# A change to a kernel

A Trainium2 kernel in Tile. Each change is traced through the code before it is run; then its result is given, and at the end why.

## The inputs

From the reference program:

~~~python
D_MODEL = 1024
BATCH = 1
SEQ = 1024
DEPTH = 1
MIX_WIDTH = D_MODEL
SSM_WIDTH = MIX_WIDTH // 2
CONV_WIDTH = MIX_WIDTH - SSM_WIDTH
SSM_GROUP = 16
SSM_N_GROUPS = SSM_WIDTH // SSM_GROUP
SSM_STATE = 64
CONV_HEAD_DIM = 64
CONV_N_HEADS = CONV_WIDTH // CONV_HEAD_DIM
CONV_K = 3
DT_MIN = 0.001
DT_MAX = 0.1
EPS = 1e-6
IN_COLS = 2 * SSM_WIDTH + 4 * CONV_WIDTH
kernel_name = "hybrid_s5_shortconv_parallel_heads"
_drawn_inputs = setup_inputs
def setup_inputs(seed: int = 0) -> dict:
    key = jax.random.key(seed)
    ks = jax.random.split(key, 20)
    f32 = jnp.float32
    x = jax.random.normal(ks[0], (BATCH, SEQ, D_MODEL), f32)
    norm_gain = 1.0 + 0.02 * jax.random.normal(ks[1], (DEPTH, D_MODEL), f32)
    w_in = jax.random.normal(ks[2], (DEPTH, D_MODEL, IN_COLS), f32) * D_MODEL ** -0.5
    n = jnp.arange(SSM_STATE, dtype=f32)
    ssm_a_re = -0.5 + 0.01 * jax.random.normal(ks[3], (DEPTH, SSM_N_GROUPS, SSM_STATE), f32)
    ssm_a_im = math.pi * n + 0.01 * jax.random.normal(ks[4], (DEPTH, SSM_N_GROUPS, SSM_STATE), f32)
    ssm_log_dt = jax.random.uniform(ks[5], (DEPTH, SSM_N_GROUPS), f32,
                                    math.log(DT_MIN), math.log(DT_MAX))
    bscale = (2.0 * SSM_GROUP) ** -0.5
    ssm_b_re = jax.random.normal(ks[6], (DEPTH, SSM_N_GROUPS, SSM_STATE, SSM_GROUP), f32) * bscale
    ssm_b_im = jax.random.normal(ks[7], (DEPTH, SSM_N_GROUPS, SSM_STATE, SSM_GROUP), f32) * bscale
    cscale = (2.0 * SSM_STATE) ** -0.5
    ssm_c_re = jax.random.normal(ks[8], (DEPTH, SSM_N_GROUPS, SSM_GROUP, SSM_STATE), f32) * cscale
    ssm_c_im = jax.random.normal(ks[9], (DEPTH, SSM_N_GROUPS, SSM_GROUP, SSM_STATE), f32) * cscale
    ssm_d = 1.0 + 0.1 * jax.random.normal(ks[10], (DEPTH, SSM_N_GROUPS, SSM_GROUP), f32)
    w_glu = jax.random.normal(ks[11], (DEPTH, SSM_WIDTH, SSM_WIDTH), f32) * SSM_WIDTH ** -0.5
    b_glu = 0.01 * jax.random.normal(ks[12], (DEPTH, SSM_WIDTH), f32)
    conv_w = jax.random.normal(ks[13], (DEPTH, CONV_K, CONV_WIDTH), f32) * CONV_K ** -0.5
    w_out = jax.random.normal(ks[14], (DEPTH, MIX_WIDTH, D_MODEL), f32) * MIX_WIDTH ** -0.5
    final_norm_gain = 1.0 + 0.02 * jax.random.normal(ks[15], (D_MODEL,), f32)
    return {"x": x, "norm_gain": norm_gain, "w_in": w_in,
            "ssm_a_re": ssm_a_re, "ssm_a_im": ssm_a_im, "ssm_log_dt": ssm_log_dt,
            "ssm_b_re": ssm_b_re, "ssm_b_im": ssm_b_im,
            "ssm_c_re": ssm_c_re, "ssm_c_im": ssm_c_im, "ssm_d": ssm_d,
            "w_glu": w_glu, "b_glu": b_glu, "conv_w": conv_w, "w_out": w_out,
            "final_norm_gain": final_norm_gain}
def setup_inputs(seed=0):
    import zlib
    import numpy as np
    out = dict(_drawn_inputs(seed))
    spreads = {}
    factors = {'norm_gain': 3.255,
     'ssm_a_re': 64.0,
     'ssm_a_im': 47.432,
     'ssm_log_dt': 48.88,
     'ssm_b_re': 64.0,
     'ssm_b_im': 64.0,
     'ssm_c_re': 64.0,
     'ssm_c_im': 64.0,
     'ssm_d': 3.412,
     'b_glu': 200.0,
     'final_norm_gain': 23.222}
    for name, (base, spread) in spreads.items():
        noise = np.random.default_rng([zlib.crc32(name.encode()), seed]).standard_normal(out[name].shape)
        drawn = base * np.exp(spread * noise) if base else spread * noise
        out[name] = __import__('jax').numpy.asarray(drawn.astype(out[name].dtype))
    for name, factor in factors.items():
        out[name] = (out[name] * factor).astype(out[name].dtype)
    return out
~~~

## The kernel

This version passes the check below.

~~~python
import itertools
import math
from contextlib import ExitStack
import concourse.bass as bass
import concourse.tile as tile
from concourse import mybir
from concourse._compat import with_exitstack
from concourse.masks import make_identity
F32 = mybir.dt.float32
F32R = mybir.dt.float32r
I32 = mybir.dt.int32
AF = mybir.ActivationFunctionType
ALU = mybir.AluOpType
MUL, ADD, SUB = ALU.mult, ALU.add, ALU.subtract
PSUM = bass.MemoryType.PSUM
DRAM = bass.MemoryType.DRAM
P = 128
D = 1024
L = 1024
T = 8
C = L // T
KT = D // P
NB = 4
G = 8
NG = 32
H = 16
S = 64
EPS = 1e-6
WARM = 34
ORDER = ("p0 0 1 m0 q0 i0 2 p1 3 4 o0 5 m1 q1 i1 6 p2 7 8 o1 z0 m2 q2 i2 9 p3 z1 10 o2 z2 m3 q3 i3 11 z3 12 13 o3 14 z4 15 "
         "z6 z5 z7")
MAGIC = 12582912.0
LOG2E = 1.4426950408889634
def _bits(v, n):
    m, e = math.frexp(v)
    return math.ldexp(round(m * (1 << n)), e - n)
def _parts(v, n, count):
    out = []
    for _ in range(count - 1):
        p = _bits(v, n)
        out.append(p)
        v -= p
    out.append(v)
    return out
@with_exitstack
def hybrid_kernel(ctx: ExitStack, tc, x, norm_gain, w_in, a_re, a_im, log_dt, b_re, b_im,
                  c_re, c_im, d_skip, w_glu, b_glu, conv_w, w_out, final_gain, out):
    nc = tc.nc
    V, A, Q, PE = nc.vector, nc.scalar, nc.gpsimd, nc.tensor
    const = ctx.enter_context(tc.tile_pool(name="const", bufs=1))
    big = ctx.enter_context(tc.tile_pool(name="big", bufs=1))
    wst = ctx.enter_context(tc.tile_pool(name="wst", bufs=2))
    dram = ctx.enter_context(tc.tile_pool(name="dram", bufs=1, space=DRAM))
    pmm = ctx.enter_context(tc.tile_pool(name="pmm", bufs=4, space=PSUM))
    psm = ctx.enter_context(tc.tile_pool(name="psm", bufs=4, space=PSUM))
    x_ci = x[0].rearrange("(c i) d -> c i d", i=T)
    out_ci = out[0].rearrange("(c i) d -> c i d", i=T)
    w_in_k = w_in[0].rearrange("(k p) n -> p k n", p=P)
    ident = const.tile([P, P], F32, name="ident")
    make_identity(nc, ident)
    sgn = const.tile([P, 1], F32, name="sgn")
    V.memset(sgn[0:S], 1.0)
    V.memset(sgn[S:P], -1.0)
    nsgn = const.tile([P, 1], F32, name="nsgn")
    V.memset(nsgn[0:S], -1.0)
    V.memset(nsgn[S:P], 1.0)
    xh = [big.tile([P, KT, 512], F32R, tag=f"xh{k}", name=f"xh{k}") for k in range(2)]
    xl = [big.tile([P, KT, 512], F32R, tag=f"xl{k}", name=f"xl{k}") for k in range(2)]
    def rsqrt_steps(parts):
        vh, y, t = (const.tile([P, 1], F32, tag=f"rs_{q}", name=f"{q}_{rsqrt_steps.n}", bufs=4) for q in ("vh", "y", "t"))
        rsqrt_steps.n += 1
        ops = [lambda: V.tensor_scalar(vh, parts[0], 0.5 / D, 0.5 * EPS, MUL, ADD)]
        for part in parts[1:]:
            ops.append(lambda part=part: V.scalar_tensor_tensor(vh, part, 0.5 / D, vh, MUL, ADD))
        ops.append(lambda: V.tensor_scalar(y.bitcast(I32), vh.bitcast(I32), -0.5, 1593268703.0, MUL, ADD))
        for _ in range(3):
            ops.append(lambda: V.scalar_tensor_tensor(t, y, vh, y, MUL, MUL))
            ops.append(lambda: V.scalar_tensor_tensor(y, t, 1.5, y, SUB, MUL, reverse0=True))
        return ops, y
    rsqrt_steps.n = 0
    def split(hi, lo, src, eng=None):
        A.copy(hi, src)
        (eng or V).tensor_tensor(lo, src, hi.bitcast(F32), SUB)
    def load_raw(c0, nm):
        wr = wst.tile([P, KT, P], F32, tag="wr", name=f"wr{nm}", bufs=2)
        nc.sync.dma_start(wr, w_in_k[:, :, c0:c0 + P])
        return wr
    def split_w(wr, nm, perm=False):
        wh = wst.tile([P, KT, P], F32R, tag="wh", name=f"wh{nm}", bufs=3)
        wl = wst.tile([P, KT, P], F32R, tag="wl", name=f"wl{nm}", bufs=3)
        if perm:
            hv, lv = (w.rearrange("p k (h g) -> p k h g", g=G) for w in (wh, wl))
            split(hv, lv, wr.rearrange("p k (g h) -> p k h g", h=H))
        else:
            split(wh, wl, wr)
        return wh, wl
    def load_w(c0, nm, perm=False):
        with tc.high_priority():
            return split_w(load_raw(c0, nm), nm, perm)
    cvp = tc.alloc_tile_pool(name="cvp", bufs=1, side="right")
    pst = tc.alloc_tile_pool(name="pstage", bufs=1, side="right")
    xw = tc.alloc_tile_pool(name="xw", bufs=1, side="right")
    par = tc.alloc_tile_pool(name="par", bufs=1)
    xpool = tc.alloc_tile_pool(name="xstage", bufs=8)
    cb = big.tile([2 * NG, 3 * S * H], F32, tag="cy", name="cb")
    cb = cb.rearrange("g (r p h) -> g r p h", h=H, r=3)
    craw = pst.tile([NG, 2, H, S], F32, name="craw")
    lam_r = pst.tile([NG, 2, 2, S], F32, name="lam_r")
    ldt = pst.tile([P, NG], F32, name="ldt")
    d_r = pst.tile([NG, H], F32, name="d_r")
    rows = pst.tile([12, P], F32, name="rows")
    rowb = pst.tile([NB, P], F32, name="rowb")
    g1r = pst.tile([KT, P], F32, name="g1r")
    g1 = const.tile([P, KT], F32, name="g1")
    x_t = [xpool.tile([P, D], F32, tag="x", name=f"x{i}") for i in range(T)]
    def halves(i):
        return (slice(0, D // 2), slice(D // 2, D)) if i < 2 else (slice(0, D),)
    def load_x(i):
        for c in halves(i):
            nc.sync.dma_start(x_t[i][:, c], x_ci[:, i, c])
    raw = []
    load_x(0)
    nc.sync.dma_start(g1r, norm_gain[0].rearrange("(k p) -> k p", p=P))
    for i in (1, "w", "w", 2, 3, 4, "w", 5, 6, 7):
        if i == "w":
            raw.append(load_raw(len(raw) * P, f"u{len(raw)}"))
        else:
            load_x(i)
    for d in range(2):
        nc.sync.dma_start(lam_r[:, 0, d, :], a_re[0])
        nc.sync.dma_start(lam_r[:, 1, d, :], a_im[0])
    nc.sync.dma_start(ldt, log_dt[0].partition_broadcast(P))
    nc.sync.dma_start(d_r, d_skip[0])
    nc.sync.dma_start(rows, conv_w[0].rearrange("k (b p) -> (k b) p", p=P))
    nc.sync.dma_start(rowb, b_glu[0].rearrange("(b p) -> b p", p=P))
    rowp = pst.tile([NB, P], F32, name="rowp")
    Q.tensor_copy(rowp.rearrange("b (h g) -> b h g", g=G), rowb.rearrange("b (g h) -> b h g", h=H))
    nc.sync.dma_start(craw[:, 0], c_re[0])
    nc.sync.dma_start(craw[:, 1], c_im[0])
    for k, src in enumerate((b_re, b_im, b_re)):
        nc.sync.dma_start(cb[NG:2 * NG, k], src[0])
        A.copy(cb[0:NG, k], craw[:, k % 2].rearrange("g h p -> g p h"))
    pw = pmm.tile([P, P], F32, tag="mm", name="ps_warm")
    for n in range(WARM):
        PE.transpose(pw, ident, ident)
    ps = pmm.tile([P, KT], F32, tag="mm", name="ps_g1")
    PE.transpose(ps, g1r, ident[0:KT, 0:KT])
    V.tensor_copy(g1, ps)
    sums = {}
    def square(i):
        ss = const.tile([P, 2], F32, tag="ss", name=f"ss{i}", bufs=4)
        sq = big.tile([P, D], F32, tag="ys2", name=f"sq{i}")
        sums[i] = []
        for k, c in enumerate(halves(i)):
            A.activation(sq[:, c], x_t[i][:, c], AF.Square, accum_out=ss[:, k:k + 1])
            sums[i].append(ss[:, k:k + 1])
    def norm(*tiles):
        todo = [rsqrt_steps(sums[i]) for i in tiles]
        for ops in itertools.zip_longest(*[ops for ops, _ in todo]):
            for op in filter(None, ops):
                op()
        for i, (_, r) in zip(tiles, todo):
            if i == 0:
                A.activation(x_t[i], x_t[i], AF.Copy, scale=r)
            else:
                cut = D // 2 if i in (1, 2) else D
                for c in range(0, D, cut):
                    V.tensor_scalar_mul(x_t[i][:, c:c + cut], x_t[i][:, c:c + cut], r)
    def turn(pair):
        pss = [psm.tile([P, 2, 2, P], F32, tag="sm", name=f"ps_x{pair}{q}") for q in range(4)]
        for j in range(2):
            for kt in range(KT):
                PE.transpose(pss[kt // 2][:, kt % 2, j], x_t[2 * pair + j][:, kt * P:(kt + 1) * P], ident)
        return pss
    def gain(pair, pss):
        n = slice(pair % 2 * 256, pair % 2 * 256 + 256)
        for kt in range(KT):
            ps = pss[kt // 2][:, kt % 2].rearrange("p a b -> p (a b)")
            if pair == 0 and kt // 2 % 2:
                V.tensor_scalar_mul(xh[0][:, kt, n], ps, g1[:, kt:kt + 1])
            else:
                A.activation(xh[pair // 2][:, kt, n], ps, AF.Copy, scale=g1[:, kt:kt + 1])
        for kt in range(KT):
            ps, hs = pss[kt // 2][:, kt % 2].rearrange("p a b -> p (a b)"), xh[pair // 2][:, kt, n]
            V.scalar_tensor_tensor(xl[pair // 2][:, kt, n], ps, g1[:, kt:kt + 1], hs.bitcast(F32), MUL, SUB)
    def product(w, half, ps, what, n=slice(0, 512), last=False):
        a, b = {"h": (w[0], xh), "l": (w[1], xh), "x": (w[0], xl)}[what]
        for kt in range(KT):
            PE.matmul(ps[:, n], a[:, kt], b[half][:, kt, n], start=what == "h" and kt == 0, stop=last and kt == KT - 1)
    def project(w, half, nm):
        ps = pmm.tile([P, 512], F32, tag="mm", name=f"mm_{nm}{half}")
        for what in "hxl":
            product(w, half, ps, what, last=what == "l")
        return ps
    uscr = dram.tile([NB, T, P, C], F32, name="uscr")
    yscr = dram.tile([NB, T, P, C], F32, name="yscr")
    zscr = dram.tile([NB, P, L], F32, name="zscr")
    def keep_u(b, half, ps):
        us = xw.tile([P, 4, C], F32, tag="us", name=f"us{b}{half}", bufs=2)
        A.copy(us, ps.rearrange("p (j c) -> p j c", c=C))
        nc.sync.dma_start(uscr[b].rearrange("j q c -> q j c")[:, 4 * half:4 * half + 4], us)
    cw = const.tile([P, 12], F32, name="cw")
    bg = const.tile([P, NB], F32, name="bg")
    lam = par.tile([P, 2, NG], F32, name="lam")
    c1 = par.tile([P, NG, H], F32, name="c1")
    c2 = par.tile([P, NG, H], F32, name="c2")
    b1 = pst.tile([P, NG, H], F32, name="b1")
    b2 = pst.tile([P, NG, H], F32, name="b2")
    dT = par.tile([H, NG], F32, name="dT")
    def transpose_params(part):
        if part == 0:
            ps = psm.tile([P, 2, NG], F32, tag="sm", name="ps_lam")
            for k in range(2):
                PE.transpose(ps[:, k], lam_r[:, k].rearrange("g d p -> g (d p)"), ident[0:NG, 0:NG])
            A.copy(lam, ps)
            ps = psm.tile([P, 16 + NG], F32, tag="sm", name="ps_rows")
            PE.transpose(ps[:, 0:12], rows, ident[0:12, 0:12])
            PE.transpose(ps[:, 12:16], rowp, ident[0:NB, 0:NB])
            PE.transpose(ps[0:H, 16:16 + NG], d_r, ident[0:NG, 0:NG])
            A.copy(cw, ps[:, 0:12])
            A.copy(bg, ps[:, 12:16])
            A.copy(dT, ps[0:H, 16:16 + NG])
            return
        off = part - 1
        for q in range(2):
            hs = slice(q * 8, q * 8 + 8)
            ps = psm.tile([P, 8, 2 * NG], F32, tag="sm", name=f"ps_cb{off}{q}")
            for h in range(8):
                PE.transpose(ps[:, h], cb[:, off:off + 2, :, 8 * q + h].rearrange("g r p -> g (r p)"), ident[0:2 * NG, 0:2 * NG])
            for dst, lo, scale in ((b2 if off else b1, NG, nsgn if off else 1.0), (c2 if off else c1, 0, -1.0 if off else sgn)):
                A.activation(dst[:, :, hs], ps[:, :, lo:lo + NG].rearrange("p h g -> p g h"), AF.Copy, scale=scale)
    uw, ups, turned = {}, {}, {}
    with tc.manual_schedule(engines={mybir.EngineType.PE, mybir.EngineType.Activation, mybir.EngineType.DVE}):
        for what in ("s0 s1 n0 n1 w0 t0 w1 g0 u00h u00l u10h u00x. s2 s3 w2 n23 u10x u10l. s4 t1 u20h u20x u20l. "
                     "g1 s5 n45 s6 s7 n67 u01h u01l u11h u11l u21h u21l t2 u01x. g2 k00 u11x. k10 u21x. k20 "
                     "u02h u02l u12h u12l u22h p0 t3 g3 u22l u02x. u12x. u22x. p1 p2 "
                     "u03h u03l u13h u13l u23h u23l u03x. k01 u13x. k11 u23x. k21").split():
            n = [int(v) for v in what[1:] if v.isdigit()]
            if what[0] == "s":
                square(n[0])
            elif what[0] == "w":
                uw[n[0]] = split_w(raw[n[0]], f"u{n[0]}", True)
            elif what[0] == "n":
                norm(*n)
            elif what[0] == "t":
                turned[n[0]] = turn(n[0])
            elif what[0] == "g":
                gain(n[0], turned[n[0]])
            elif what[0] == "p":
                transpose_params(n[0])
            elif what[0] == "u":
                b, quarter = n
                if quarter % 2 == 0 and what[3] == "h":
                    ups[b] = pmm.tile([P, 512], F32, tag="mm", name=f"mm_u{b}{quarter // 2}")
                product(uw[b], quarter // 2, ups[b], what[3], slice(quarter % 2 * 256, quarter % 2 * 256 + 256), what[-1] == ".")
            else:
                keep_u(n[0], n[1], ups[n[0]])
    xpool.release()
    w = load_w(3 * P, "u3", True)
    for half in range(2):
        keep_u(3, half, project(w, half, "u3"))
    xw.release()
    are, aim = lam[:, 0], lam[:, 1]
    sh = [P, NG]
    def small(nm):
        return par.tile(sh, F32, tag=nm, name=nm)
    def exp(dst, src, nm):
        t = [small(f"e{k}") for k in range(5)]
        xc, k0, r, p, k1 = t
        V.tensor_scalar(xc, src, -160.0, 160.0, ALU.max, ALU.min)
        V.tensor_scalar(k0, xc, LOG2E, MAGIC, MUL, ADD)
        V.tensor_scalar(k0, k0, MAGIC, None, SUB)
        hi, lo = _parts(math.log(2.0), 14, 2)
        V.scalar_tensor_tensor(r, k0, -hi, xc, MUL, ADD)
        V.scalar_tensor_tensor(r, k0, -lo, r, MUL, ADD)
        V.tensor_scalar(p, r, 1.0 / 5040.0, None, MUL)
        for n in (720.0, 120.0, 24.0, 6.0, 2.0, 1.0):
            V.scalar_tensor_tensor(p, p, 1.0 / n, r, ADD, MUL)
        V.tensor_scalar(p, p, 1.0, None, ADD)
        V.tensor_scalar(k1, k0, 0.5, MAGIC, MUL, ADD)
        V.tensor_scalar(k1, k1, MAGIC, None, SUB)
        V.tensor_tensor(k0, k0, k1, SUB)
        V.tensor_scalar(r.bitcast(I32), k1, 127.0, 8388608.0, ADD, MUL)
        V.tensor_scalar(xc.bitcast(I32), k0, 127.0, 8388608.0, ADD, MUL)
        V.tensor_tensor(p, p, r, MUL)
        V.tensor_tensor(dst, p, xc, MUL)
    def sincos(sn, cs, th):
        k0, r, r2, k1 = (small(f"e{k}") for k in range(4))
        src = th
        for period, big_ in ((2048.0 * math.pi, True), (math.pi, False)):
            V.tensor_scalar(k0, src, 1.0 / period, MAGIC, MUL, ADD)
            V.tensor_scalar(k0, k0, MAGIC, None, SUB)
            for part in _parts(period, 11, 3):
                V.scalar_tensor_tensor(r, k0, -part, src, MUL, ADD)
                src = r
        V.tensor_scalar(k1, k0, 0.5, MAGIC, MUL, ADD)
        V.tensor_scalar(k1, k1, MAGIC, None, SUB)
        V.scalar_tensor_tensor(k1, k1, -2.0, k0, MUL, ADD)
        V.tensor_tensor(k1, k1, k1, MUL)
        V.tensor_scalar(k1, k1, -2.0, 1.0, MUL, ADD)
        V.tensor_tensor(r2, r, r, MUL)
        for dst, first in ((sn, 1), (cs, 0)):
            cf = [(-1.0) ** n / math.factorial(2 * n + first) for n in range(8)]
            V.tensor_scalar(dst, r2, cf[7], None, MUL)
            for n in range(6, 0, -1):
                V.scalar_tensor_tensor(dst, dst, cf[n], r2, ADD, MUL)
            if first:
                V.scalar_tensor_tensor(dst, dst, 1.0, r, ADD, MUL)
                V.tensor_tensor(dst, dst, k1, MUL)
            else:
                V.scalar_tensor_tensor(dst, dst, 1.0, k1, ADD, MUL)
    dt, th, mag, sn, cs = (small(n) for n in ("dt", "th", "mag", "sn", "cs"))
    exp(dt, ldt, "dt")
    V.tensor_tensor(th, are, dt, MUL)
    exp(mag, th, "mag")
    V.tensor_tensor(th, aim, dt, MUL)
    sincos(sn, cs, th)
    ap = par.tile([P, 2, NG, T + 1], F32, name="ap")
    V.memset(ap[:, 0, :, 0], 1.0)
    V.memset(ap[:, 1, :, 0], 0.0)
    V.tensor_tensor(ap[:, 0, :, 1], mag, cs, MUL)
    V.tensor_tensor(ap[:, 1, :, 1], mag, sn, MUL)
    t1 = par.tile([P, NG, 4], F32, name="t1")
    for n in (1, 2, 4):
        ar, ai = (ap[:, k, :, 1:1 + n] for k in range(2))
        br, bi = (ap[:, k, :, n:n + 1].to_broadcast([P, NG, n]) for k in range(2))
        dr, di = (ap[:, k, :, 1 + n:1 + 2 * n] for k in range(2))
        tt = t1[:, :, 0:n]
        V.tensor_tensor(dr, ar, br, MUL)
        V.tensor_tensor(tt, ai, bi, MUL)
        V.tensor_tensor(dr, dr, tt, SUB)
        V.tensor_tensor(di, ar, bi, MUL)
        V.tensor_tensor(tt, ai, br, MUL)
        V.tensor_tensor(di, di, tt, ADD)
    apr = par.tile([P, 2, NG, T], F32, name="apr")
    for n in range(T):
        Q.tensor_copy(apr[:, :, :, n], ap[:, :, :, T - 1 - n])
    den, pre, qre, qim, tm = (small(n) for n in ("e0", "e1", "qre", "qim", "e2"))
    V.tensor_tensor(den, are, are, MUL)
    V.tensor_tensor(tm, aim, aim, MUL)
    V.tensor_tensor(den, den, tm, ADD)
    V.reciprocal(den, den)
    V.tensor_scalar(pre, ap[:, 0, :, 1], 1.0, None, SUB)
    pim = ap[:, 1, :, 1]
    V.tensor_tensor(qre, pre, are, MUL)
    V.tensor_tensor(tm, pim, aim, MUL)
    V.tensor_tensor(qre, qre, tm, ADD)
    V.tensor_tensor(qre, qre, den, MUL)
    V.tensor_tensor(qim, pim, are, MUL)
    V.tensor_tensor(tm, pre, aim, MUL)
    V.tensor_tensor(qim, qim, tm, SUB)
    V.tensor_tensor(qim, qim, den, MUL)
    bb = par.tile([P, NG, H], F32, name="bb")
    bs = par.tile([P, NG, H], F32, name="bs")
    tb = pst.tile([P, NG, H], F32, name="tb")
    qr_b, qi_b = (q.unsqueeze(2).to_broadcast([P, NG, H]) for q in (qre, qim))
    V.tensor_tensor(bb, b1, qr_b, MUL)
    V.tensor_tensor(tb, b2, qi_b, MUL)
    V.tensor_tensor(bb, bb, tb, ADD)
    V.tensor_tensor(bs, b2, qr_b, MUL)
    V.tensor_tensor(tb, b1, qi_b, MUL)
    V.tensor_tensor(bs, bs, tb, SUB)
    rho = small("rho")
    V.tensor_tensor(rho, mag, mag, MUL)
    V.tensor_tensor(rho, rho, rho, MUL)
    V.tensor_tensor(rho, rho, rho, MUL)
    rot = pst.tile([P, 2, 7, NG], F32, name="rot")
    for n in range(9):
        c_, s_ = (cs, sn) if n < 3 else (rot[:, 0, n - 3], rot[:, 1, n - 3])
        oc, os_ = (cs, sn) if n < 2 else (rot[:, 0, n - 2], rot[:, 1, n - 2])
        V.tensor_tensor(tm, c_, c_, MUL)
        V.tensor_tensor(den, s_, s_, MUL)
        V.tensor_tensor(pre, c_, s_, MUL)
        V.tensor_tensor(oc, tm, den, SUB)
        V.tensor_scalar(os_, pre, 2.0, None, MUL)
    rotc = par.tile([P, 7, NB, 3, G // 2], F32, name="rotc")
    for k, (src, scale) in enumerate(((0, 1.0), (1, -1.0), (1, 1.0))):
        for half in range(2):
            ps_, gs_ = slice(half * S, half * S + S), slice(half * G // 2, half * G // 2 + G // 2)
            A.activation(rotc[ps_, :, :, k], rot[ps_, src].rearrange("p n (b g) -> p n b g", g=G)[:, :, :, gs_], AF.Copy, scale=scale)
    pst.release()
    ssm = tc.alloc_tile_pool(name="ssm", bufs=1, reuse_waits="tile")
    cy = big.tile([P, NB, L], F32, tag="cy", name="cy")
    def scratch(b, nm, n):
        if b % 2:
            return ssm.tile([P, G, P], F32, tag=nm, name=f"{nm}{b}")
        return big.tile([P, G, P], F32, tag=f"ys{n}", name=f"{nm}{b}")
    toep = [ssm.tile([P, G, P], F32, name=f"tp{k}") for k in range(2)]
    for tp in toep:
        Q.memset(tp, 0.0)
    def ssm_prep(b):
        g0 = b * G
        gs = slice(g0, g0 + G)
        vv = ssm.tile([P, G, T + 1, H], F32, tag="vv", name=f"vv{b}", bufs=2)
        tv = ssm.tile([P, G, T + 1, H], F32, tag="tv", name=f"tv{b}")
        rr = ssm.tile([P, G, T, H], F32, tag="rr", name=f"rr{b}")
        tr = tv[:, :, 0:T]
        bc = [P, G, T, H]
        V.tensor_tensor(rr, bb[:, gs].unsqueeze(2).to_broadcast(bc), apr[:, 0, gs].unsqueeze(3).to_broadcast(bc), MUL)
        V.tensor_tensor(tr, bs[:, gs].unsqueeze(2).to_broadcast(bc), apr[:, 1, gs].unsqueeze(3).to_broadcast(bc), MUL)
        V.tensor_tensor(rr, rr, tr, ADD)
        bc = [P, G, T + 1, H]
        V.tensor_tensor(vv, c1[:, gs].unsqueeze(2).to_broadcast(bc), ap[:, 0, gs].unsqueeze(3).to_broadcast(bc), MUL)
        V.tensor_tensor(tv, c2[:, gs].unsqueeze(2).to_broadcast(bc), ap[:, 1, gs].unsqueeze(3).to_broadcast(bc), MUL)
        V.tensor_tensor(vv, vv, tv, ADD)
        ec = ssm.tile([P, 2, G // 2, C], F32, tag="ec", name=f"ec{b}")
        te = ssm.tile([P, 2, G // 2, C // 2], F32, tag="te", name=f"te{b}")
        V.memset(ec[:, 0, :, 0], 1.0)
        V.memset(ec[:, 1, :, 0], 0.0)
        for n in range(7):
            ln = 1 << n
            dst = ec[:, :, :, ln:2 * ln]
            for k in range(2):
                V.tensor_tensor(te[:, k, :, 0:ln], ec[:, 1 - k, :, 0:ln], rotc[:, n, b, 1 + k].unsqueeze(2).to_broadcast([P, G // 2, ln]), MUL)
            V.tensor_tensor(dst, ec[:, :, :, 0:ln], rotc[:, n, b, 0].unsqueeze(1).unsqueeze(3).to_broadcast([P, 2, G // 2, ln]), MUL)
            V.tensor_tensor(dst, dst, te[:, :, :, 0:ln], ADD)
        ee = ssm.tile([P, 2, G, C], F32, tag="ee", name=f"ee{b}")
        for half in range(2):
            for to in range(2):
                nc.sync.dma_start(ee[to * S:to * S + S, :, half * G // 2:half * G // 2 + G // 2], ec[half * S:half * S + S])
        return vv, ee, rr
    def ssm_inject(b, prep):
        vv, ee, rr = prep
        w1 = scratch(b, "w1", 3)
        for q in range(2):
            ps = psm.tile([P, 4, P], F32, tag="sm", name=f"ps_w1{b}{q}")
            for g in range(4):
                PE.transpose(ps[:, g], rr[:, 4 * q + g].rearrange("p t h -> p (t h)"), ident)
            A.copy(w1[:, 4 * q:4 * q + 4], ps)
        return w1
    def ssm_lags(b, prep):
        g0 = b * G
        gs = slice(g0, g0 + G)
        vv, ee, rr = prep
        kp = ssm.tile([H, G, T, H], F32, tag="kp", name=f"kp{b}")
        for q in range(2):
            ps = psm.tile([H, 4, P], F32, tag="sm", name=f"ps_k{b}{q}")
            for g in range(4):
                PE.matmul(ps[:, g], bb[:, g0 + 4 * q + g], vv[:, 4 * q + g, 0:T].rearrange("p t h -> p (t h)"),
                          start=True, stop=True)
            A.copy(kp[:, 4 * q:4 * q + 4], ps.rearrange("p g (t h) -> p g t h", h=H))
        dd = ssm.tile([H, G, H], F32, tag="dd", name=f"dd{b}")
        V.tensor_tensor(dd, dT[:, gs].unsqueeze(2).to_broadcast([H, G, H]),
                        ident[0:H, 0:H].unsqueeze(1).to_broadcast([H, G, H]), MUL)
        V.tensor_tensor(kp[:, :, 0], kp[:, :, 0], dd, ADD)
        tp = toep[b % 2]
        for j in range(T):
            nc.sync.dma_start(tp[H * j:H * j + H, :, H * j:P], kp.rearrange("p g t h -> p g (t h)")[:, :, 0:P - H * j])
        return tp
    def ssm_in(b, prep, w1):
        g0 = b * G
        vv, ee, rr = prep
        u2 = scratch(b, "u2", 0)
        nc.sync.dma_start(u2.rearrange("p g c -> p (g c)"), uscr[b].rearrange("j (h g) c -> (j h) (g c)", g=G))
        xa = scratch(b, "xa", 1)
        xb = scratch(b, "xb", 2)
        lo, up = slice(0, S), slice(S, P)
        for q in range(2):
            gs = slice(4 * q, 4 * q + 4)
            ps = psm.tile([P, 4, C], F32, tag="sm", name=f"ps_s{b}{q}")
            for g in range(4 * q, 4 * q + 4):
                PE.matmul(ps[:, g - 4 * q], w1[:, g], u2[:, g], start=True, stop=True)
            A.copy(xb[lo, gs], ps[up])
            A.activation(xb[up, gs], ps[lo], AF.Copy, scale=-1.0)
            V.tensor_tensor(xa[:, gs], ps, ee[:, 0, gs], MUL)
            V.tensor_tensor(xb[:, gs], xb[:, gs], ee[:, 1, gs], MUL)
            V.tensor_tensor(xa[:, gs], xa[:, gs], xb[:, gs], ADD)
            for g in range(4 * q, 4 * q + 4):
                V.tensor_tensor_scan(xa[:, g], rho[:, g0 + g:g0 + g + 1].to_broadcast([P, C]), xa[:, g], 0.0, MUL, ADD)
            A.activation(xb[lo, gs], xa[up, gs], AF.Copy, scale=-1.0)
            A.copy(xb[up, gs], xa[lo, gs])
        for q in range(2):
            gs = slice(4 * q, 4 * q + 4)
            V.tensor_tensor(xa[:, gs], xa[:, gs], ee[:, 0, gs], MUL)
            V.tensor_tensor(xb[:, gs], xb[:, gs], ee[:, 1, gs], MUL)
            V.tensor_tensor(xa[:, gs], xa[:, gs], xb[:, gs], ADD)
        return u2, xa, xb
    def ssm_out(b, prep, tp, st):
        vv = prep[0]
        u2, xa, xb = st
        for q in range(2):
            ps = psm.tile([P, 4, C], F32, tag="sm", name=f"ps_y{b}{q}")
            for k in range(4):
                g = 4 * q + k
                PE.matmul(ps[:, k], tp[:, g], u2[:, g], start=True, stop=False)
                PE.matmul(ps[:, k, 1:C], vv[:, g, 1:T + 1].rearrange("p t h -> p (t h)"), xa[:, g, 0:C - 1],
                          start=False, stop=True)
            t = xb[:, 4 * q:4 * q + 4]
            A.activation(t, ps, AF.Square)
            V.tensor_scalar(t, t, 0.044715, 1.0, MUL, ADD)
            V.tensor_tensor(t, t, ps, MUL)
            A.activation(t, t, AF.Sigmoid, scale=2.0 * math.sqrt(2.0 / math.pi))
            V.tensor_tensor(t, t, ps, MUL)
        nc.sync.dma_start(yscr[b].rearrange("i (h g) c -> (i h) (g c)", g=G), xb.rearrange("p g c -> p (g c)"))
    cv = {}
    def conv_hc(b, half):
        c0 = 2 * 512 + b * P
        if half == 0:
            vp = cvp.tile([P, T + 2, C], F32, tag="vp", name=f"vp{b}")
            cv[b] = vp, load_w(c0, f"h{b}"), load_w(c0 + 1024, f"c{b}")
        vp, w_h, w_c = cv[b]
        ph = project(w_h, half, f"h{b}")
        hs = cvp.tile([P, 512], F32, tag="ev", name=f"hs{b}{half}", bufs=3)
        A.copy(hs, ph)
        pc = project(w_c, half, f"c{b}")
        V.tensor_tensor(vp[:, 2 + 4 * half:6 + 4 * half].rearrange("p i c -> p (i c)"), hs, pc, MUL)
        if half == 0:
            return
        yb = cy[:, b]
        V.memset(vp[:, 0:2, 0], 0.0)
        V.tensor_copy(vp[:, 0:2, 1:C], vp[:, T:T + 2, 0:C - 1])
        A.activation(yb, vp[:, 0:T].rearrange("p i c -> p (i c)"), AF.Copy, scale=cw[:, b:b + 1])
        for k in (1, 2):
            V.scalar_tensor_tensor(yb, vp[:, k:k + T].rearrange("p i c -> p (i c)"), cw[:, 4 * k + b:4 * k + b + 1], yb, MUL, ADD)
    def conv_bz(b, half):
        c0 = 2 * 512 + b * P
        yb = cy[:, b]
        if half == 0:
            cv[b] = load_w(c0 + 512, f"b{b}"), load_w(c0 + 1536, f"z{b}")
        w_b, w_z = cv[b]
        n = slice(half * 512, half * 512 + 512)
        pb = project(w_b, half, f"b{b}")
        V.tensor_tensor(yb[:, n], yb[:, n], pb, MUL)
        pz = project(w_z, half, f"z{b}")
        sg = cvp.tile([P, 512], F32, tag="ev", name=f"sg{b}{half}", bufs=3)
        A.activation(sg, pz, AF.Sigmoid)
        V.tensor_tensor(sg, sg, pz, MUL)
        Q.tensor_tensor(yb[:, n], yb[:, n], sg, MUL)
    zw = {}
    def gate_z(b, half):
        if half == 0:
            zw[b] = load_w(512 + b * P, f"zs{b}", True)
        pz = project(zw[b], half, f"zs{b}")
        sg = cvp.tile([P, 512], F32, tag="ev", name=f"sgs{b}{half}", bufs=3)
        A.activation(sg, pz, AF.Sigmoid)
        V.tensor_tensor(sg, sg, pz, MUL)
        nc.sync.dma_start(zscr[b][:, half * 512:half * 512 + 512], sg)
    prep, inj, lags, st = {}, {}, {}, {}
    for what in ORDER.split():
        n = int(what.lstrip("pmiqoz"))
        if what[0] == "p":
            prep[n] = ssm_prep(n)
        elif what[0] == "m":
            inj[n] = ssm_inject(n, prep[n])
        elif what[0] == "q":
            lags[n] = ssm_lags(n, prep[n])
        elif what[0] == "i":
            with tc.high_priority():
                st[n] = ssm_in(n, prep[n], inj[n])
        elif what[0] == "o":
            ssm_out(n, prep[n], lags[n], st[n])
        elif what[0] == "z":
            gate_z(n // 2, n % 2)
        else:
            (conv_bz if n & 2 else conv_hc)(n // 4, n % 2)
    ssm.release()
    par.release()
    cvp.release()
    ph2 = tc.alloc_tile_pool(name="ph2", bufs=1, reuse_waits="tile")
    sh, sl = (ph2.tile([P, NB, L], F32R, name=f"s{k}") for k in "hl")
    wg = ph2.tile([P, 2, NB, 512], F32R, tag="wg", name="wg")
    ch, cl = (ph2.tile([P, NB, L], F32R, name=f"c{k}") for k in "hl")
    sp = tc.alloc_tile_pool(name="sp", bufs=2, reuse_waits="tile")
    def load_rows(view, k, ncol, nm):
        wr = wst.tile([P, ncol], F32, tag="wr", name=f"wr{nm}")
        nc.sync.dma_start(wr, view[k * P:k * P + P].rearrange("(g h) n -> h g n", h=H))
        return wr
    for k in range(NB):
        wr = load_rows(w_glu[0], k, 512, f"g{k}")
        hv, lv = (wg[:, m, k].rearrange("p (e h g) -> p e h g", h=H, g=G) for m in range(2))
        split(hv, lv, wr.rearrange("p (e g h) -> p e h g", h=H, g=G))
    ys = [big.tile([P, T, C], F32, tag=f"ys{b}", name=f"ys{b}") for b in range(NB)]
    for b in range(NB):
        nc.sync.dma_start(ys[b], yscr[b].rearrange("i q c -> q i c"))
        ys[b] = ys[b].rearrange("p i c -> p (i c)")
        for half in range(2):
            n = slice(half * 512, half * 512 + 512)
            split(sh[:, b, n], sl[:, b, n], ys[b][:, n], V if half else Q)
    woh, wol = [None] * 2, [None] * 2
    def load_out(part):
        woh[part] = big.tile([P, NB, D], F32R, tag="xh0" if part else "xh1", name=f"woh{part}")
        wol[part] = big.tile([P, NB, D], F32R, tag="xl0" if part else "xl1", name=f"wol{part}")
        for k in range(NB):
            if part:
                wr = wst.tile([P, D], F32, tag="wr", name=f"wro{k}")
                nc.sync.dma_start(wr, w_out[0, 512 + k * P:512 + k * P + P])
            else:
                wr = load_rows(w_out[0], k, D, f"os{k}")
            split(woh[part][:, k], wol[part][:, k], wr, V)
    for b in range(NB):
        split(ch[:, b], cl[:, b], cy[:, b], V)
    load_out(1)
    for half in range(2):
        n = slice(half * 512, half * 512 + 512)
        zt = [sp.tile([P, 512], F32, tag="zt", name=f"zt{e}{half}", bufs=4) for e in range(NB)]
        for e in range(NB):
            nc.sync.dma_start(zt[e], zscr[e][:, n])
            ps = pmm.tile([P, 512], F32, tag="mm", name=f"glu{e}{half}")
            es = slice(e * P, e * P + P)
            for m, (a, y) in enumerate(((0, sh), (1, sh), (0, sl))):
                for k in range(NB):
                    PE.matmul(ps, wg[:, a, k, es], y[:, k, n], start=m + k == 0, stop=m == 2 and k == NB - 1)
            sg = sp.tile([P, 512], F32, tag="sg", name=f"sgl{e}{half}")
            A.activation(sg, ps, AF.Sigmoid, bias=bg[:, e:e + 1])
            V.tensor_tensor(zt[e], zt[e], ys[e][:, n], MUL)
            V.tensor_tensor(ys[e][:, n], zt[e], sg, MUL)
        for e in range(NB):
            split(sh[:, e, n], sl[:, e, n], ys[e][:, n], V)
        if half == 0:
            load_out(0)
    x4 = big.tile([P, 4, D], F32, tag="cy", name="x4")
    sqs = ph2.tile([P, 3, D], F32, tag="wg", name="sqs")
    sq, g2b, xg = sqs[:, 0], sqs[:, 1], sqs[:, 2]
    nc.sync.dma_start(g2b, final_gain.partition_broadcast(P))
    for i in range(T):
        last = i == T - 1
        xr = x4[:, i % 4]
        nc.sync.dma_start(xr, x_ci[:, i, :])
        ns = slice(i * P, i * P + P)
        cuts = (0, 512, 768, D) if last else (0, 512, D)
        cols = [slice(a, b) for a, b in zip(cuts, cuts[1:])]
        pss = [pmm.tile([P, 512], F32, tag="mm", name=f"o{i}{q}") for q in range(len(cols))]
        order = [(k, q) for k in (4, 5, 6, 7, 0, 1, 2, 3) for q in range(len(cols))]
        if last:
            order.sort(key=lambda kq: kq[1])
        for k, q in order:
            yh, yl = (sh, sl) if k < NB else (ch, cl)
            wh, wl = woh[k // NB], wol[k // NB]
            k4, c = k % NB, cols[q]
            ps = pss[q][:, 0:c.stop - c.start]
            PE.matmul(ps, yh[:, k4, ns], wh[:, k4, c], start=k == 4, stop=False)
            PE.matmul(ps, yh[:, k4, ns], wl[:, k4, c], start=False, stop=False)
            PE.matmul(ps, yl[:, k4, ns], wh[:, k4, c], start=False, stop=k == 3)
        part = sp.tile([P, 4], F32, tag="ss2", name=f"ssp{i}")
        for q, c in enumerate(cols):
            V.tensor_tensor(xr[:, c], xr[:, c], pss[q][:, 0:c.stop - c.start], ADD)
            A.activation(sq[:, c], xr[:, c], AF.Square, accum_out=part[:, q:q + 1])
            if last:
                Q.tensor_tensor(xg[:, c], xr[:, c], g2b[:, c], MUL)
            if q == 0:
                steps, r = rsqrt_steps([part[:, q:q + 1] for q in range(len(cols))])
            steps.pop(0)()
        for step in steps:
            step()
        if last:
            A.activation(xr[:, 512:D], xg[:, 512:D], AF.Copy, scale=r)
            V.tensor_scalar_mul(xr[:, 0:512], xg[:, 0:512], r)
            nc.sync.dma_start(out_ci[:, i, 0:512], xr[:, 0:512])
            nc.scalar.dma_start(out_ci[:, i, 512:D], xr[:, 512:D])
        else:
            V.scalar_tensor_tensor(xr, xr, r, g2b, MUL, MUL)
            nc.sync.dma_start(out_ci[:, i, :], xr)
    sp.release()
    ph2.release()
_INS = ['x', 'norm_gain', 'w_in', 'ssm_a_re', 'ssm_a_im', 'ssm_log_dt', 'ssm_b_re', 'ssm_b_im', 'ssm_c_re', 'ssm_c_im',
        'ssm_d', 'w_glu', 'b_glu', 'conv_w', 'w_out', 'final_norm_gain']
_OUTS = [((1, 1024, 1024), 'float32')]
def kernel(**inputs):
    import numpy as _np
    import concourse.bacc as _bacc
    import concourse.tile as _tile
    from concourse import mybir as _mybir
    from concourse.bass_utils import run_bass_kernel_spmd as _run
    nc = _bacc.Bacc("TRN2", target_bir_lowering=False, num_devices=1, dynamic_dma_scratch_size=1024)
    arrays, args = {}, []
    for name in _INS:
        a = _np.ascontiguousarray(inputs[name])
        arrays[f"in_{name}_dram"] = a
        args.append(nc.dram_tensor(f"in_{name}_dram", a.shape, _mybir.dt.from_np(a.dtype), kind="ExternalInput").ap())
    for i, (shape, dtype) in enumerate(_OUTS):
        dt = _mybir.dt.from_np(_np.dtype(dtype))
        args.append(nc.dram_tensor(f"out_{i}_dram", shape, dt, kind="ExternalOutput").ap())
    with _tile.TileContext(nc) as tc:
        hybrid_kernel(tc, *args)
    r = _run(nc, [arrays], core_ids=[0])
    got = tuple(r.results[0][f"out_{i}_dram"] for i in range(len(_OUTS)))
    return got[0]
~~~

## The check

Each version is built for the chip and then run in the instruction-level simulator with its race detector on. The run must end, and the outputs must be finite and agree with the reference within bounds. A version can fail by a data race, a semaphore race, a deadlock, NaN or inf, wrong values, a read of memory that it has not written, or a refusal by the build. The simulator fills memory that was never written with NaN and refuses most reads of bytes that still belong to an earlier tile. Tile gives a tile its slot at its first write; tiles of one tag take their slots in the order in which the code first writes them, while other ready work may be reordered; a deadlock over slots is found when the kernel is built.

## Change 1, to the kernel above

~~~diff
--- before.py
+++ after.py
@@ -26,7 +26,10 @@
 H = 16
 S = 64
 EPS = 1e-6
-WARM = 34
+WARM = (26, 8, 14)
+START = ("s0 w0 c n0 s1 W0 n1 W1 w1 t0 L0 g0 L1 U010hl x0 u010x. W2 s2 s3 W3 L2 n23 u20hx u30hx L3 t1 u230l. g1 s4 x1 s5 n45 "
+         "U01231h u01lx. k00 u11lx. k10 t2 u21lx. k20 u31lx. k30 g2 s6 x2 s7 n67 U01232h u01232l u01232x. p0 t3 g3 x3 p1 p2 "
+         "U01233h u03lx. k01 u13lx. k11 u23lx. k21 u33lx. k31")
 ORDER = ("p0 0 1 m0 q0 i0 2 p1 3 4 o0 5 m1 q1 i1 6 p2 7 8 o1 z0 m2 q2 i2 9 p3 z1 10 o2 z2 m3 q3 i3 11 z3 12 13 o3 14 z4 15 "
          "z6 z5 z7")
 MAGIC = 12582912.0
@@ -85,18 +88,13 @@
         wr = wst.tile([P, KT, P], F32, tag="wr", name=f"wr{nm}", bufs=2)
         nc.sync.dma_start(wr, w_in_k[:, :, c0:c0 + P])
         return wr
-    def split_w(wr, nm, perm=False):
-        wh = wst.tile([P, KT, P], F32R, tag="wh", name=f"wh{nm}", bufs=3)
-        wl = wst.tile([P, KT, P], F32R, tag="wl", name=f"wl{nm}", bufs=3)
-        if perm:
-            hv, lv = (w.rearrange("p k (h g) -> p k h g", g=G) for w in (wh, wl))
-            split(hv, lv, wr.rearrange("p k (g h) -> p k h g", h=H))
-        else:
+    def load_w(c0, nm):
+        with tc.high_priority():
+            wr = load_raw(c0, nm)
+            wh = wst.tile([P, KT, P], F32R, tag="wh", name=f"wh{nm}", bufs=3)
+            wl = wst.tile([P, KT, P], F32R, tag="wl", name=f"wl{nm}", bufs=3)
             split(wh, wl, wr)
-        return wh, wl
-    def load_w(c0, nm, perm=False):
-        with tc.high_priority():
-            return split_w(load_raw(c0, nm), nm, perm)
+            return wh, wl
     cvp = tc.alloc_tile_pool(name="cvp", bufs=1, side="right")
     pst = tc.alloc_tile_pool(name="pstage", bufs=1, side="right")
     xw = tc.alloc_tile_pool(name="xw", bufs=1, side="right")
@@ -121,9 +119,13 @@
     raw = []
     load_x(0)
     nc.sync.dma_start(g1r, norm_gain[0].rearrange("(k p) -> k p", p=P))
-    for i in (1, "w", "w", 2, 3, 4, "w", 5, 6, 7):
+    for i in (1, "w", "w", 2, 3, "w", "w", 4, 5, 6, 7):
         if i == "w":
-            raw.append(load_raw(len(raw) * P, f"u{len(raw)}"))
+            n = len(raw)
+            wr = (wst.tile([P, KT, P], F32, tag="wr", name=f"wru{n}", bufs=2) if n < 2 else
+                  big.tile([P, KT, P], F32, tag="ys1" if n == 2 else "ys3", name=f"wru{n}"))
+            nc.sync.dma_start(wr, w_in_k[:, :, n * P:n * P + P])
+            raw.append(wr)
         else:
             load_x(i)
     for d in range(2):
@@ -133,19 +135,15 @@
     nc.sync.dma_start(d_r, d_skip[0])
     nc.sync.dma_start(rows, conv_w[0].rearrange("k (b p) -> (k b) p", p=P))
     nc.sync.dma_start(rowb, b_glu[0].rearrange("(b p) -> b p", p=P))
-    rowp = pst.tile([NB, P], F32, name="rowp")
-    Q.tensor_copy(rowp.rearrange("b (h g) -> b h g", g=G), rowb.rearrange("b (g h) -> b h g", h=H))
     nc.sync.dma_start(craw[:, 0], c_re[0])
     nc.sync.dma_start(craw[:, 1], c_im[0])
     for k, src in enumerate((b_re, b_im, b_re)):
         nc.sync.dma_start(cb[NG:2 * NG, k], src[0])
         A.copy(cb[0:NG, k], craw[:, k % 2].rearrange("g h p -> g p h"))
     pw = pmm.tile([P, P], F32, tag="mm", name="ps_warm")
-    for n in range(WARM):
-        PE.transpose(pw, ident, ident)
-    ps = pmm.tile([P, KT], F32, tag="mm", name="ps_g1")
-    PE.transpose(ps, g1r, ident[0:KT, 0:KT])
-    V.tensor_copy(g1, ps)
+    def warm(count):
+        for n in range(count):
+            PE.transpose(pw, ident, ident)
     sums = {}
     def square(i):
         ss = const.tile([P, 2], F32, tag="ss", name=f"ss{i}", bufs=4)
@@ -160,15 +158,14 @@
             for op in filter(None, ops):
                 op()
         for i, (_, r) in zip(tiles, todo):
-            if i == 0:
-                A.activation(x_t[i], x_t[i], AF.Copy, scale=r)
-            else:
-                cut = D // 2 if i in (1, 2) else D
-                for c in range(0, D, cut):
-                    V.tensor_scalar_mul(x_t[i][:, c:c + cut], x_t[i][:, c:c + cut], r)
+            cut = D // 2 if i < 4 else D
+            for c in range(0, D, cut):
+                V.tensor_scalar_mul(x_t[i][:, c:c + cut], x_t[i][:, c:c + cut], r)
     def turn(pair):
         pss = [psm.tile([P, 2, 2, P], F32, tag="sm", name=f"ps_x{pair}{q}") for q in range(4)]
         for j in range(2):
+            if pair == 0 and j == 1:
+                warm(WARM[2])
             for kt in range(KT):
                 PE.transpose(pss[kt // 2][:, kt % 2, j], x_t[2 * pair + j][:, kt * P:(kt + 1) * P], ident)
         return pss
@@ -176,16 +173,15 @@
         n = slice(pair % 2 * 256, pair % 2 * 256 + 256)
         for kt in range(KT):
             ps = pss[kt // 2][:, kt % 2].rearrange("p a b -> p (a b)")
-            if pair == 0 and kt // 2 % 2:
-                V.tensor_scalar_mul(xh[0][:, kt, n], ps, g1[:, kt:kt + 1])
-            else:
-                A.activation(xh[pair // 2][:, kt, n], ps, AF.Copy, scale=g1[:, kt:kt + 1])
+            A.activation(xh[pair // 2][:, kt, n], ps, AF.Copy, scale=g1[:, kt:kt + 1])
+    def rest(pair, pss):
+        n = slice(pair % 2 * 256, pair % 2 * 256 + 256)
         for kt in range(KT):
             ps, hs = pss[kt // 2][:, kt % 2].rearrange("p a b -> p (a b)"), xh[pair // 2][:, kt, n]
             V.scalar_tensor_tensor(xl[pair // 2][:, kt, n], ps, g1[:, kt:kt + 1], hs.bitcast(F32), MUL, SUB)
-    def product(w, half, ps, what, n=slice(0, 512), last=False):
+    def product(w, half, ps, what, n=slice(0, 512), last=False, kts=range(KT)):
         a, b = {"h": (w[0], xh), "l": (w[1], xh), "x": (w[0], xl)}[what]
-        for kt in range(KT):
+        for kt in kts:
             PE.matmul(ps[:, n], a[:, kt], b[half][:, kt, n], start=what == "h" and kt == 0, stop=last and kt == KT - 1)
     def project(w, half, nm):
         ps = pmm.tile([P, 512], F32, tag="mm", name=f"mm_{nm}{half}")
@@ -198,7 +194,8 @@
     def keep_u(b, half, ps):
         us = xw.tile([P, 4, C], F32, tag="us", name=f"us{b}{half}", bufs=2)
         A.copy(us, ps.rearrange("p (j c) -> p j c", c=C))
-        nc.sync.dma_start(uscr[b].rearrange("j q c -> q j c")[:, 4 * half:4 * half + 4], us)
+        for j in range(4):
+            nc.sync.dma_start(uscr[b, 4 * half + j].rearrange("(h g) c -> g h c", g=G), us[:, j])
     cw = const.tile([P, 12], F32, name="cw")
     bg = const.tile([P, NB], F32, name="bg")
     lam = par.tile([P, 2, NG], F32, name="lam")
@@ -215,7 +212,7 @@
             A.copy(lam, ps)
             ps = psm.tile([P, 16 + NG], F32, tag="sm", name="ps_rows")
             PE.transpose(ps[:, 0:12], rows, ident[0:12, 0:12])
-            PE.transpose(ps[:, 12:16], rowp, ident[0:NB, 0:NB])
+            PE.transpose(ps[:, 12:16], rowb, ident[0:NB, 0:NB])
             PE.transpose(ps[0:H, 16:16 + NG], d_r, ident[0:NG, 0:NG])
             A.copy(cw, ps[:, 0:12])
             A.copy(bg, ps[:, 12:16])
@@ -231,34 +228,49 @@
                 A.activation(dst[:, :, hs], ps[:, :, lo:lo + NG].rearrange("p h g -> p g h"), AF.Copy, scale=scale)
     uw, ups, turned = {}, {}, {}
     with tc.manual_schedule(engines={mybir.EngineType.PE, mybir.EngineType.Activation, mybir.EngineType.DVE}):
-        for what in ("s0 s1 n0 n1 w0 t0 w1 g0 u00h u00l u10h u00x. s2 s3 w2 n23 u10x u10l. s4 t1 u20h u20x u20l. "
-                     "g1 s5 n45 s6 s7 n67 u01h u01l u11h u11l u21h u21l t2 u01x. g2 k00 u11x. k10 u21x. k20 "
-                     "u02h u02l u12h u12l u22h p0 t3 g3 u22l u02x. u12x. u22x. p1 p2 "
-                     "u03h u03l u13h u13l u23h u23l u03x. k01 u13x. k11 u23x. k21").split():
+        for what in START.split():
             n = [int(v) for v in what[1:] if v.isdigit()]
             if what[0] == "s":
                 square(n[0])
             elif what[0] == "w":
-                uw[n[0]] = split_w(raw[n[0]], f"u{n[0]}", True)
+                warm(WARM[n[0]])
+            elif what[0] == "c":
+                ps = pmm.tile([P, KT], F32, tag="mm", name="ps_g1")
+                PE.transpose(ps, g1r, ident[0:KT, 0:KT])
+                V.tensor_copy(g1, ps)
+            elif what[0] == "W":
+                pools = [(wst, "wh", 3), (wst, "wl", 3)] if n[0] < 3 else [(big, "ys0", 1), (wst, "wr", 2)]
+                uw[n[0]] = [pool.tile([P, KT, P], F32R, tag=tag, name=f"{m}u{n[0]}", bufs=bufs)
+                            for m, (pool, tag, bufs) in zip(("wh", "wl"), pools)]
+                A.copy(uw[n[0]][0], raw[n[0]])
+            elif what[0] == "L":
+                V.tensor_tensor(uw[n[0]][1], raw[n[0]], uw[n[0]][0].bitcast(F32), SUB)
             elif what[0] == "n":
                 norm(*n)
             elif what[0] == "t":
                 turned[n[0]] = turn(n[0])
             elif what[0] == "g":
                 gain(n[0], turned[n[0]])
+            elif what[0] == "x":
+                rest(n[0], turned[n[0]])
             elif what[0] == "p":
                 transpose_params(n[0])
-            elif what[0] == "u":
-                b, quarter = n
-                if quarter % 2 == 0 and what[3] == "h":
-                    ups[b] = pmm.tile([P, 512], F32, tag="mm", name=f"mm_u{b}{quarter // 2}")
-                product(uw[b], quarter // 2, ups[b], what[3], slice(quarter % 2 * 256, quarter % 2 * 256 + 256), what[-1] == ".")
+            elif what[0] in "uU":
+                blocks, quarter = n[:-1], n[-1]
+                cols = slice(quarter % 2 * 256, quarter % 2 * 256 + 256)
+                parts = what.strip("uU0123.")
+                for b in blocks:
+                    if quarter % 2 == 0 and "h" in parts:
+                        ups[b] = pmm.tile([P, 512], F32, tag="mm", name=f"mm_u{b}{quarter // 2}")
+                if what[0] == "u":
+                    todo = [(b, part, range(KT)) for b in blocks for part in parts]
+                else:
+                    todo = [(b, part, [kt]) for kt in range(KT) for b in blocks for part in parts]
+                for b, part, kts in todo:
+                    product(uw[b], quarter // 2, ups[b], part, cols, what[-1] == "." and part == parts[-1], kts)
             else:
                 keep_u(n[0], n[1], ups[n[0]])
     xpool.release()
-    w = load_w(3 * P, "u3", True)
-    for half in range(2):
-        keep_u(3, half, project(w, half, "u3"))
     xw.release()
     are, aim = lam[:, 0], lam[:, 1]
     sh = [P, NG]
@@ -529,7 +541,7 @@
     zw = {}
     def gate_z(b, half):
         if half == 0:
-            zw[b] = load_w(512 + b * P, f"zs{b}", True)
+            zw[b] = load_w(512 + b * P, f"zs{b}")
         pz = project(zw[b], half, f"zs{b}")
         sg = cvp.tile([P, 512], F32, tag="ev", name=f"sgs{b}{half}", bufs=3)
         A.activation(sg, pz, AF.Sigmoid)
@@ -561,17 +573,14 @@
     wg = ph2.tile([P, 2, NB, 512], F32R, tag="wg", name="wg")
     ch, cl = (ph2.tile([P, NB, L], F32R, name=f"c{k}") for k in "hl")
     sp = tc.alloc_tile_pool(name="sp", bufs=2, reuse_waits="tile")
-    def load_rows(view, k, ncol, nm):
-        wr = wst.tile([P, ncol], F32, tag="wr", name=f"wr{nm}")
-        nc.sync.dma_start(wr, view[k * P:k * P + P].rearrange("(g h) n -> h g n", h=H))
-        return wr
     for k in range(NB):
-        wr = load_rows(w_glu[0], k, 512, f"g{k}")
-        hv, lv = (wg[:, m, k].rearrange("p (e h g) -> p e h g", h=H, g=G) for m in range(2))
-        split(hv, lv, wr.rearrange("p (e g h) -> p e h g", h=H, g=G))
+        wr = wst.tile([P, 512], F32, tag="wr", name=f"wrg{k}")
+        nc.sync.dma_start(wr, w_glu[0, k * P:k * P + P])
+        split(wg[:, 0, k], wg[:, 1, k], wr)
     ys = [big.tile([P, T, C], F32, tag=f"ys{b}", name=f"ys{b}") for b in range(NB)]
     for b in range(NB):
-        nc.sync.dma_start(ys[b], yscr[b].rearrange("i q c -> q i c"))
+        for i in range(T):
+            nc.sync.dma_start(ys[b][:, i], yscr[b, i].rearrange("(h g) c -> g h c", g=G))
         ys[b] = ys[b].rearrange("p i c -> p (i c)")
         for half in range(2):
             n = slice(half * 512, half * 512 + 512)
@@ -581,11 +590,8 @@
         woh[part] = big.tile([P, NB, D], F32R, tag="xh0" if part else "xh1", name=f"woh{part}")
         wol[part] = big.tile([P, NB, D], F32R, tag="xl0" if part else "xl1", name=f"wol{part}")
         for k in range(NB):
-            if part:
-                wr = wst.tile([P, D], F32, tag="wr", name=f"wro{k}")
-                nc.sync.dma_start(wr, w_out[0, 512 + k * P:512 + k * P + P])
-            else:
-                wr = load_rows(w_out[0], k, D, f"os{k}")
+            wr = wst.tile([P, D], F32, tag="wr", name=f"wro{part}{k}")
+            nc.sync.dma_start(wr, w_out[0, 512 * part + k * P:512 * part + k * P + P])
             split(woh[part][:, k], wol[part][:, k], wr, V)
     for b in range(NB):
         split(ch[:, b], cl[:, b], cy[:, b], V)
~~~

### Trace

1. The hunks in order.
- `WARM` becomes a triple and `START` is a new token string.
- `split_w` goes, and `load_w` loses `perm`.
- The raw loads become four. u0 and u1 use `wst` tag `wr`; u2 and u3 use `big` tags `ys1` and `ys3`.
- `rowp` is removed and `rowb` is transposed in its place.
- The warm transposes and the `g1` transpose move into the manual schedule.
- `norm` uses the Vector engine for every tile.
- `turn` warms between j=0 and j=1, and `gain` splits into `gain` and `rest`.
- `product` takes `kts`.
- `keep_u` becomes four DMAs with rearranged rows.
- The token loop is rewritten, and block 3 joins it.
- `gate_z`, the `w_glu` load and the `w_out` load use natural row order. The `ys` load becomes eight DMAs per block.

2. Channel order of u. Before, the weight columns were permuted, so row q of u was h*8+g. Now `A.copy(uw[n[0]][0], raw[n[0]])` keeps q = g*16+h. The store is `uscr[b, 4 * half + j].rearrange("(h g) c -> g h c", g=G)` from `us[:, j]`. Source row 0 (g=0,h=0) goes to row 0. Row 17 (g=1,h=1) goes to row 9. Row 127 (g=7,h=15) goes to 15*8+7=127. `ssm_in` still reads `"j (h g) c -> (j h) (g c)"`, so uscr holds what it held before. For `half`=1, j=3 the index is 7, the last.

3. Is that DMA legal? The SBUF side stays `[128,128]` with partitions in dim 0, and the DRAM side is [8,16,128]. The Trainium skill's DMA page warns of an SBUF pattern whose later dim steps partitions; the printed SBUF operand has no such dim, and the blocking is on the DRAM side. The removed `load_rows` paired a `[P, ncol]` tile with a [16,8,n] DRAM view, so unequal shapes with equal counts build in that direction. Here the SBUF side is the source; how the builder balances that direction is not printed. A small risk stays.

4. Order of y. `yscr` is still written as row h*8+g. The read `yscr[b, i].rearrange("(h g) c -> g h c", g=G)` into `ys[b][:, i]` puts (g,h) at partition g*16+h. The i range is 0 to 7 and fills all 1024 columns before `split` reads them. So ys is natural.

5. Do all partners of ys follow? `w_glu` rows are natural, `wg[:, 0, k]` columns are natural, and `bg` comes from `rowb`, natural. `zs` weights are unpermuted, so `zscr` is natural. `w_out[0, 512 * part + k * P ...]` with part 0 gives natural SSM rows, and part 1 gives rows 512 up, as before. `conv_w` was never permuted. No leftover user of `rowp`, `load_rows` or `perm` is left.

6. Parsing of the tokens. `"U010hl"` gives n=[0,1,0], blocks [0,1], quarter 0, `strip` leaves "hl". `"u230l."` gives blocks [2,3], quarter 0, "l", stop set. `"U01231h"` gives blocks 0..3, quarter 1. `"u01lx."` gives block 0, quarter 1, stop on "x". `"u01232x."` gives quarter 2, stop at kt=7. `"k31"` gives keep_u(3,1). `"c"` gives an empty n that is not indexed. Every block and quarter gets h, l and x once:
- q0: 0,1 by U010hl+u010x; 2,3 by u20hx,u30hx+u230l.
- q1: U01231h, then lx each.
- q2: U01232h, then u01232l and u01232x.
- q3: U01233h, then lx each.

7. Accumulation bits. Start is set for "h" and kt==0 only, and clears the whole bank's bits. Could it cut an open group in the same bank? For U010hl, the kt=0 order is b0 h, b0 l, b1 h, b1 l, in separate banks. Quarter 1's start on a bank comes after u010x. and u230l. have closed quarter 0; quarter 3 starts after u01232x. The finished columns keep their data, since only bits clear.

8. Operands before use. x0 precedes u010x.; g0, L0 and L1 precede U010hl. W2 and W3 precede u20hx and u30hx, and L2 and L3 precede u230l. g1 and x1 precede U01231h. g2 and x2 precede quarter 2; g3 and x3 precede quarter 3. n0 and n1 precede t0, n23 precedes t1, n45 precedes t2, n67 precedes t3. `c` writes g1 before g0. All are first written under the same names.

9. `pmm` slots, four under `mm`: pw, ps_g1, mm_u00, mm_u10. mm_u20 is the fifth and needs pw's slot; pw is last written by `warm(WARM[2])` inside t0, earlier on PE. mm_u30 takes ps_g1's slot, free after the Vector copy in c. Half 1 takes four more at U01232h, after k00, k10, k20 and k30. No wait points forward.

10. `psm`, four slots. t1 needs g0 and x0 done, t2 needs g1 and x1, p0 (two tiles) needs g2 and x2, t3 needs p0's copies. p1 and p2 come after x3. Each reader stands earlier in START. Vector and Scalar reads of one bank are serialised by Tile's dependencies.

11. SBUF tags. `wr`: wru0, wru1, then wlu3, first written at L3; L0 and L1 read the older ones earlier. The next raw (h0) follows the tag's order. `ys0`: whu3, then u2 of block 0. `ys1`: wru2, then xa. `ys3`: wru3, then w1. `ys2`: the sq tiles, then xb. Each is KT*P*4 = 4096 bytes, the tag's size already, so nothing grows. `wh` and `wl` hold u0..u2 in three slots; h0 takes whu0's after u03lx.

12. Statistics tiles. `ss` has four slots: s4 needs ss0, read in n0. `rs_*` has four: n45 reuses tiles of n0 and n1, finished. `us` has two: k20 waits for the four DMAs of k00, which depend only on earlier Scalar work.

13. Many DMAs feeding one reader: u2 now waits on eight stores, `split` of ys on eight loads. `toep` already feeds a matmul from eight DMAs, and Tile emits the waits. Rounding is unchanged: still hi·hi, lo·hi and hi·lo in fp32.

14. Weighing. Slots, flags, orders and layouts all close on printed lines. The riskiest new access is the SBUF-source store in `keep_u`; the matching `"j (h g) c -> (j h) (g c)"` read closes its mapping, while its build rests on shape balancing of a kind used in the other direction. The forecast is a pass, with a refusal by the build or a slot deadlock as the remote alternatives.

Verdict before the run: it passes the check (chance of passing: 87 in 100).

### Result

The version passed the check. It also gave the right result on a Trainium2 chip.

## Why change 1 passed

A near version deadlocked:

~~~text
DeadlockException: Deadlock detected!
Tile mm_u30_405 (needed by I-406, InstMatmult from kernel.py::185) is waiting for a slot of tag 'mm' of pool 'pmm' (bufs=4); all of that tag's slots are held by mm_u00_291, mm_u10_292, mm_u20_388, ps_warm_154.
Tile wrc0_1252 (needed by I-1253, InstDMACopy from kernel.py::89) is waiting for a slot of tag 'wr' of pool 'wst' (bufs=2); all of that tag's slots are held by wlu3_359, wrh0_1246.
Tile whh0_1248 (needed by I-1250, InstTensorCopy from kernel.py::85) is waiting for a slot of tag 'wh' of pool 'wst' (bufs=3); all of that tag's slots are held by whu0_219, whu1_236, whu2_349.
[cut]
~~~

From that version to this one:

~~~diff
--- before.py
+++ after.py
@@ -29,5 +29,5 @@
 WARM = (26, 8, 14)
 START = ("s0 w0 c n0 s1 W0 n1 W1 w1 t0 L0 g0 L1 U010hl x0 u010x. W2 s2 s3 W3 L2 n23 u20hx u30hx L3 t1 u230l. g1 s4 x1 s5 n45 "
-         "U01231h u01lx. k00 u11lx. k10 t2 u21lx. k20 u31lx. k30 g2 s6 x2 s7 n67 U01232h u0123l u0123x. p0 t3 g3 x3 p1 p2 "
+         "U01231h u01lx. k00 u11lx. k10 t2 u21lx. k20 u31lx. k30 g2 s6 x2 s7 n67 U01232h u01232l u01232x. p0 t3 g3 x3 p1 p2 "
          "U01233h u03lx. k01 u13lx. k11 u23lx. k21 u33lx. k31")
 ORDER = ("p0 0 1 m0 q0 i0 2 p1 3 4 o0 5 m1 q1 i1 6 p2 7 8 o1 z0 m2 q2 i2 9 p3 z1 10 o2 z2 m3 q3 i3 11 z3 12 13 o3 14 z4 15 "
@@ -165,5 +165,5 @@
         pss = [psm.tile([P, 2, 2, P], F32, tag="sm", name=f"ps_x{pair}{q}") for q in range(4)]
         for j in range(2):
-            if pair + j == 1:
+            if pair == 0 and j == 1:
                 warm(WARM[2])
             for kt in range(KT):
@@ -195,5 +195,6 @@
         us = xw.tile([P, 4, C], F32, tag="us", name=f"us{b}{half}", bufs=2)
         A.copy(us, ps.rearrange("p (j c) -> p j c", c=C))
-        nc.sync.dma_start(uscr[b].rearrange("j (h g) c -> g h j c", g=G)[:, :, 4 * half:4 * half + 4], us)
+        for j in range(4):
+            nc.sync.dma_start(uscr[b, 4 * half + j].rearrange("(h g) c -> g h c", g=G), us[:, j])
     cw = const.tile([P, 12], F32, name="cw")
     bg = const.tile([P, NB], F32, name="bg")
@@ -579,5 +580,6 @@
     ys = [big.tile([P, T, C], F32, tag=f"ys{b}", name=f"ys{b}") for b in range(NB)]
     for b in range(NB):
-        nc.sync.dma_start(ys[b], yscr[b].rearrange("i (h g) c -> g h i c", g=G))
+        for i in range(T):
+            nc.sync.dma_start(ys[b][:, i], yscr[b, i].rearrange("(h g) c -> g h c", g=G))
         ys[b] = ys[b].rearrange("p i c -> p (i c)")
         for half in range(2):
~~~

The easiest place to break is the four-slot tag `mm`. In START order its first writers are `ps_warm` (`w0`), `ps_g1` (`c`), the u0 and u1 tiles (`U010hl`), then the u2 and u3 tiles (`u20hx u30hx`). The last two need both early tiles released. `ps_g1` ends at its Vector copy in `c`. `ps_warm` ends at its last transpose, so every `warm` must stand before `u30hx`. The line `if pair == 0 and j == 1:` allows the third warm only inside `t0`, which precedes it.

The near version tested `pair + j == 1`. That is true for pair 0, j 1, and again for pair 1, j 0, so `t1` also warmed. `t1` stands after `u30hx`. In the manual PE order the first u3 matmul waited for a slot that `ps_warm` would release only after a later PE instruction. The message names this: `mm_u30_405` waits, and the holders are `mm_u00_291, mm_u10_292, mm_u20_388, ps_warm_154`. The `wr` and `wh` waits are likely downstream: `wlu3` and the three `wh` holders are still read by later u products, and `wrh0` is read by the split that itself waits for a `wh` slot.

The rule comes from the stated slot order, the code's `manual_schedule`, and the message.

The trace in hindsight. Step 9 decided it: pw is "last written by `warm(WARM[2])` inside t0", and "No wait points forward". It did not test the condition on `turn(1)`, where `pair == 0` is false.

Step 9 is false in "mm_u20 is the fifth and needs pw's slot". It needs any free slot, and `ps_g1` is released earlier, in `c`. The near message shows u2 holding a slot while `ps_warm` still holds its own, so u3 was the tile left waiting.

Step 13 says "`split` of ys on eight loads". Each `split` reads 512 columns, the bytes of four loads. Its "Rounding is unchanged" is also false: the three kinds of product are the same, but `U010hl` alternates h and l at each `kt` in one bank, so the fp32 sums are formed in another order. The check allows this within its bounds.

Step 3 left the builder's shape balancing open as a guess. The result settles that it builds, and the chip run settles the row mapping.

To carry over. When filler work on a long-lived tile moves into a fixed engine order, evaluate its condition for every call and check that the tile's last access stands before the first write of the tile needing its slot.
